# A change to a kernel

A Trainium2 kernel in Tile. Each change is traced through the code before it is run; then its result is given, and at the end why.

## The inputs

From the reference program:

~~~python
D_MODEL = 1024
BATCH = 1
SEQ = 512
DEPTH = 2
CTX_LEN = 256
GRID_W = 64
POOL_WIDTH = D_MODEL // 4
POOL_WINDOWS = (2, 4, 8, 16)
POOL_GROUP = POOL_WIDTH // len(POOL_WINDOWS)
SGU_WIDTH = D_MODEL // 4
SGU_HEADS = 4
SGU_HEAD_DIM = SGU_WIDTH // SGU_HEADS
SGU_CHUNK = 128
ATTN_WIDTH = D_MODEL - POOL_WIDTH - SGU_WIDTH
HEAD_DIM = 64
N_HEADS = ATTN_WIDTH // HEAD_DIM
N_KV_HEADS = 2
KV_GROUP = N_HEADS // N_KV_HEADS
KV_WIDTH = N_KV_HEADS * HEAD_DIM
Q_BLOCK = 128
ROPE_THETA = 10000.0
ROPE_AXIS_FREQS = HEAD_DIM // 4
MIX_WIDTH = POOL_WIDTH + SGU_WIDTH + ATTN_WIDTH
OFF_POOL = 0
OFF_U = OFF_POOL + POOL_WIDTH
OFF_V = OFF_U + SGU_WIDTH
OFF_Q = OFF_V + SGU_WIDTH
OFF_K = OFF_Q + ATTN_WIDTH
OFF_VAL = OFF_K + KV_WIDTH
IN_WIDTH = OFF_VAL + KV_WIDTH
N_EXPERTS = 16
EXPERT_FF = D_MODEL
EC_CAPACITY_FACTOR = 2
DN_ALPHA = (2 * DEPTH) ** 0.25
DN_BETA = (8 * DEPTH) ** -0.25
LN_EPS = 1e-6
kernel_name = "hybrid_pool_sgu_gqa_ec_moe_deepnorm"
~~~

The reference program's inputs, by name, type and shape:

~~~text
x: float32 [1, 512, 1024]
c: float32 [1, 1024]
ctx: float32 [1, 256, 1024]
c_ctx: float32 [1024]
w_mod: float32 [2, 1024, 6144]
b_mod: float32 [2, 6144]
w_in: float32 [2, 1024, 1536]
pool_w: float32 [2, 4, 64, 64]
pool_scale: float32 [2, 256]
sgu_g: float32 [2, 4, 64]
sgu_w: float32 [2, 4, 128, 128]
sgu_b: float32 [2, 4, 128]
q_g: float32 [2, 64]
k_g: float32 [2, 64]
w_out: float32 [2, 1024, 1024]
ln1_g: float32 [2, 1024]
ln1_b: float32 [2, 1024]
w_router: float32 [2, 1024, 16]
w1: float32 [2, 16, 1024, 1024]
w3: float32 [2, 16, 1024, 1024]
w2: float32 [2, 16, 1024, 1024]
ln2_g: float32 [2, 1024]
ln2_b: float32 [2, 1024]
~~~

## The kernel

This version passes the check below. Parts that the changes do not touch are left out, as marked.

~~~python
import math
from contextlib import ExitStack
import numpy as np
import concourse.bass as bass
import concourse.tile as tile
from concourse import mybir
F32 = mybir.dt.float32
F32R = mybir.dt.float32r
I32 = mybir.dt.int32
U32 = mybir.dt.uint32
AF = mybir.ActivationFunctionType
OP = mybir.AluOpType
AX = mybir.AxisListType
PSUM = bass.MemoryType.PSUM
D = 1024
KC = 8
S = 512
C = 256
LT, CT = 4, 2
DEPTH = 2
HD = 64
NE = 16
FF = 1024
CAPL, CAPC = 64, 32
CAPS, REPS = (CAPL, CAPC), (2, 4)
EPS = 1e-6
ALPHA = float((2 * DEPTH) ** 0.25)
QK_SCALE = HD ** -0.5
GRID_W = 64
WINDOWS = (2, 4, 8, 16)
HEAD_ORDER = (0, 4, 1, 5, 2, 6, 3, 7)
MIXER = {"s2": (2, 2), "po": (1, 1), "bk": (3, 1)}
RING = 4
ORD = -1
SPARE = 2
RING2, RING3 = (6, 4), (8, 6)
LAG = 2
def step(gens, n=1):
    while n and gens:
        if next(gens[0], None):
            n -= 1
        else:
            gens.pop(0)
class Net:
    def __init__(self, tc, a, out):
        self.tc, self.nc, self.a, self.out = tc, tc.nc, a, out
        self.n = 0
        self.es = ExitStack()
        self.es.enter_context(tc.manual_schedule(engines={mybir.EngineType.SP}))
    def pool(self, name, side=None, space=None, stack=None):
        kw = {}
        if space is not None:
            kw["space"] = space
        else:
            kw["reuse_waits"] = "tile"
        if side is not None:
            kw["side"] = side
        self.n += 1
        return (stack or self.es).enter_context(self.tc.tile_pool(name=f"{name}{self.n}", bufs=1, **kw))
    def T(self, pool, shape, tag, dt=F32, bufs=None):
        self.n += 1
        return pool.tile(list(shape), dt, name=f"{tag}_{self.n}", tag=tag, bufs=bufs)
    def P(self, tag):
        return self.T(self.ps, self.banks[tag][1], tag, bufs=self.banks[tag][0])
    def psum(self, stack, **banks):
        self.banks = {t: (n, [128, 512 * b]) for t, (n, b) in banks.items()}
        self.ps = self.pool("ps", space=PSUM, stack=stack)
    def tap(self, name, ap):
        if name in self.a: self.nc.gpsimd.dma_start(self.a[name], ap)
    def load_half(self, name, *sel):
        src = self.a[name]
        for i in sel[:-2]:
            src = src[i]
        c, h = sel[-2:]
        w = self.T(self.ring, [128, 2048], "ring", bufs=RING).rearrange("p (k f) -> p k f", f=512)
        self.nc.sync.dma_start(w, src[512 * h:512 * h + 512, c:c + 512].rearrange("(k p) f -> p k f", p=128))
        return [w[:, k, :] for k in range(4)]
    def load_cols(self, *sel):
        return self.load_half(*sel, 0) + self.load_half(*sel, 1)
    def setup(self):
        nc, a, tc = self.nc, self.a, self.tc
        self.const = self.pool("const", side="left")
        self.small = self.pool("small", side="left")
        self.ring = self.pool("ring", side="left")
        cst = self.const
        def load(name, shape):
            t = self.T(cst, shape, name)
            nc.scalar.dma_start(t, a[name])
            return t
        self.sil = load("cc", [128, KC, 32])
        self.ident = load("ident", [128, 128])
        nc.scalar.activation(self.sil, self.sil, AF.Silu)
        self.mh = self.T(cst, [128, 16], "mh")
        nc.vector.memset(self.mh, -0.5)
        self.bcol = self.T(cst, [128, DEPTH, 48], "bcol")
        nc.gpsimd.dma_start(self.bcol, a["b_cols"])
        self.selb = self.T(cst, [128, 2, 128], "selb")
        nc.gpsimd.dma_start(self.selb, a["selb"])
        self.part = self.T(cst, [128, 2], "partcols")
        nc.gpsimd.dma_start(self.part, a["partcols"])
        self.xbuf = tc.dram_tile([S + C, D], F32, name="xbuf")
        self.tab, self.acc = {}, {}
        for l in range(DEPTH):
            for s in range(0 if l == DEPTH - 1 else 2):
                n, rep = ((LT, 2), (CT, 4))[s]
                self.tab[l, s] = tc.dram_tile([128 * n * rep, D // rep], F32, name=f"tab{l}{s}")
                self.acc[l, s] = tc.dram_tile([128 * n * rep, D // rep], F32, name=f"acc{l}{s}")
    def tokens(self, t, s):
        return t.rearrange("(t p h) f -> t p (h f)", p=128, h=(2, 4)[s])
    def mod_group(self, l, g, wm=None):
        nc, a = self.nc, self.a
        kind, half = divmod(g, 2)
        wm = wm or self.load_cols("w_mod", l, 512 * g)
        ps = self.P("bk")
        for k in range(KC):
            t = k % 4
            nc.tensor.matmul(ps[32 * t:32 * t + 32, :], self.sil[:, k, :], wm[k], start=k < 4, stop=k >= 4)
        if kind in (2, 5):
            part = self.T(self.small, [128, 512], "gpart", bufs=2)
            nc.scalar.activation(part, ps, AF.Copy)
            nc.gpsimd.dma_start(part[2:3, :], a["b_mod"][l:l + 1, g * 512:(g + 1) * 512])
            self.gpart[l, kind, half] = part
            return
        part = self.T(self.small, [128, 512], "mpart", bufs=1)
        nc.scalar.activation(part, ps, AF.Copy)
        if (l, kind) not in self.cols:
            self.cols[l, kind] = self.T(self.small, [128, KC, 2], f"cols{l}{kind}", bufs=1)
        dst = self.cols[l, kind][:, 4 * half:4 * half + 4, :]
        pt = self.P("bk")
        for c in range(4):
            nc.tensor.transpose(pt[:, 128 * c:128 * c + 128], part[:, 128 * c:128 * c + 128], self.ident)
        nc.vector.tensor_reduce(
            dst, pt.rearrange("p (c t s) -> p c s t", t=4, s=32)[:, :, 0:2, :], axis=AX.X, op=OP.add)
        nc.vector.tensor_add(dst, dst, self.bcol[:, l, 4 * g:4 * g + 4, None].to_broadcast([128, 4, 2]))
        if kind in (1, 4):
            nc.vector.tensor_scalar(dst, dst, 1.0, None, op0=OP.add)
    def rstd(self, ss, n, scale, tag):
        nc = self.nc
        v = self.T(self.small, [128, n], tag + "v", bufs=4)
        nc.vector.tensor_scalar(v, ss, scale, EPS, op0=OP.mult, op1=OP.add)
        r = self.T(self.small, [128, n], tag + "r", bufs=4)
        nc.gpsimd.tensor_tensor(r, v, self.mh[:, :n], op=OP.pow)
        return r
    def normalized(self, src, dst, st=None):
        nc = self.nc
        if st is None:
            st = self.T(self.small, [128, 2, 6], "lnst", bufs=4)
            for c in range(2):
                nc.vector.bn_stats(st[:, c], src[:, 512 * c:512 * c + 512])
        m, r = self.moments(st)
        nc.scalar.activation(dst, src, AF.Identity, bias=self.shift(m, r), scale=r)
    def moments(self, st):
        nc = self.nc
        mv = self.T(self.small, [128, 2], "lnmv", bufs=4)
        nc.vector.bn_aggr(mv, st)
        return mv[:, 0:1], self.rstd(mv[:, 1:2], 1, 1.0, "ln")
    def shift(self, m, r):
        nb = self.T(self.small, [128, 1], "lnnb", bufs=4)
        self.nc.vector.scalar_tensor_tensor(nb, m, -1.0, r, op0=OP.mult, op1=OP.mult)
        return nb
    def split(self, src, hi, lo):
        nc = self.nc
        nc.scalar.activation(hi, src, AF.Copy)
        nc.vector.tensor_sub(lo, src, hi.bitcast(F32))
    def mm3(self, ps, ahi, alo, bhi, blo, start, stop):
        nc = self.nc
        nc.tensor.matmul(ps, ahi, bhi, start=start, stop=False)
        nc.tensor.matmul(ps, ahi, blo, start=False, stop=False)
        nc.tensor.matmul(ps, alo, bhi, start=False, stop=stop)
    def mixer(self, l, xs, left, prev):
        nc, a = self.nc, self.a
        last = l == DEPTH - 1
        NT = LT + CT
        streams = [(0, 0, LT)] + ([] if last else [(1, LT, CT)])
        both = [(0, 0, LT), (1, LT, CT)]
        pre_stack = ExitStack()
        pre = self.pool("pre", side=self.B, stack=pre_stack)
        xh = {}
        def fetch(t):
            if xs is None:
                xh[t] = self.T(pre, [128, D], "xh", bufs=NT)
                nc.sync.dma_start(xh[t], a["x"][128 * t:128 * t + 128] if t < LT
                                  else a["ctx"][128 * (t - LT):128 * (t - LT) + 128])
        def norm(t):
            if xs is None:
                self.normalized(xh[t], xh[t])
            else:
                xh[t] = self.T(pre, [128, D], "xh", bufs=NT)
                self.normalized(xs[t], xh[t])
        raw0 = {}
        def half0(h):
            if h == 0:
                for t in range(LT):
                    fetch(t)
                for t in range(LT):
                    norm(t)
            if l == 0:
                self.mod_group(l, 2 + h)
            if h == 0:
                for t in range(LT, NT):
                    fetch(t)
            if l == 0:
                self.mod_group(l, h)
            if h == 0:
                for t in range(LT, NT):
                    norm(t)
            for k, w in enumerate(self.load_half("w_in", l, 0, 0, h)):
                raw0[4 * h + k] = w
            if h == 1 and l > 0:
                for t in range(NT):
                    nc.sync.dma_start(self.xbuf[128 * t:128 * t + 128], xs[t])
        half0(0)
        sh1, sc1 = self.cols[l, 0], self.cols[l, 1]
        mx = self.pool("mx", side=self.A, stack=left)
# ... lines 215 to 219 left out
        def columns(k):
            if k == 4:
                half0(1)
            for s, t0, n in both:
                ps = self.P("bk")
                for i in range(n):
                    nc.tensor.transpose(ps[:, 128 * i:128 * i + 128], xh[t0 + i][:, 128 * k:128 * k + 128], self.ident)
# ... lines 227 to 232 left out
        def project(g, raw, prepare, evacuate):
# ... lines 234 to 237 left out
            for k in range(KC):
# ... lines 239 to 243 left out
                for t in toks:
# ... lines 245 to 247 left out
                    elif k == 0 and t >= LT:
                        pss[t] = self.P("po" if t == LT else "bk")
                    n = 256 if (last and t >= LT) else 512
                    tk = slice(128 * t, 128 * t + 128)
# ... lines 252 to 254 left out
        def plain(dst):
            def evacuate(t, ps, n):
                if t % 2:
                    nc.scalar.activation(dst[:, t, :n], ps[:, :n], AF.Copy)
                else:
                    nc.vector.tensor_copy(dst[:, t, :n], ps[:, :n])
            return evacuate
        at = {}
        def evac0(t, ps, n):
            if t == 0:
                self.tap(f"hT{l}", hc.bitcast(F32))
                self.tap(f"hTl{l}", hcl.bitcast(F32))
                pre_stack.close()
                prev.close()
                at.update(self.at_tiles(l, at_stack))
            plain(at["Z0"])(t, ps, n)
        project(0, raw0, columns, evac0)
        pool, Z0, kT, qkg, rt = at["pool"], at["Z0"], at["kT"], at["qkg"], at["rt"]
        def put(k, cols, src):
            nc.scalar.activation(hc[:, k, cols], src, AF.Copy)
            nc.vector.tensor_sub(hcl[:, k, cols], src, hc[:, k, cols].bitcast(F32))
        def keys():
# ... lines 277 to 301 left out
            for h in range(2):
                for x in range(2):
                    for s, t0, n in both:
                        pt = self.P("bk")
                        for i in range(n):
                            nc.tensor.transpose(pt[:, 128 * i:128 * i + 128],
# ... lines 308 to 310 left out
        def plain(dst):
            def evacuate(t, ps, n):
                n = n if isinstance(n, slice) else slice(0, n)
                src = ps[:, :n.stop - n.start]
                if t % 2:
                    nc.scalar.activation(dst[:, t, n], src, AF.Copy)
                else:
                    nc.vector.tensor_copy(dst[:, t, n], src)
            return evacuate
        def pooling(s, t0, n):
            for cch in range(2):
                ps = self.P("bk")
                for i in range(n):
                    src = [(i, 0 if i == 0 else (2 if i == n - 1 else 1))]
                    if i > 0:
                        src.append((i - 1, 3))
                    if i < n - 1:
                        src.append((i + 1, 4))
                    for m, (ti, blk) in enumerate(src):
                        for h in range(2):
                            g = 2 * cch + h
# ... lines 332 to 336 left out
                yield True
                po = self.P("bk")
                nc.tensor.matmul(po[:, :128 * n], at["pw"][:, cch, :], p1[:, :128 * n], start=True, stop=True)
                nc.vector.tensor_scalar(Z0[:, t0:t0 + n, 256 + 128 * cch:384 + 128 * cch],
# ... lines 341 to 343 left out
        def pooled(s, t0, n):
            for cch in range(2):
                src = Z0[:, t0:t0 + n, 256 + 128 * cch:384 + 128 * cch]
                c = slice(128 * t0, 128 * (t0 + n))
                hi = hc[:, cch, c].rearrange("p (t c) -> p t c", c=128)
                nc.scalar.activation(hi, src, AF.Copy)
                yield True
                nc.gpsimd.tensor_sub(hcl[:, cch, c].rearrange("p (t c) -> p t c", c=128), src, hi.bitcast(F32))
        def gating(s, t0, n):
# ... lines 353 to 378 left out
            for h in range(4):
                ps = self.P("bk")
                p3 = ps[:, :64 * n].rearrange("p (c d) -> p c d", d=64)
                nc.tensor.matmul(p3, at["sw"][:, h, :], v[:, :, 64 * h:64 * h + 64], start=True, stop=True)
# ... lines 383 to 386 left out
            for cch in range(2):
                pt = self.P("bk")
                for i in range(n):
                    nc.tensor.transpose(pt[:, 128 * i:128 * i + 128], at["ge"][:, t0 + i, 128 * cch:128 * cch + 128],
# ... lines 391 to 393 left out
        def queries(t, qT, zq):
# ... lines 395 to 422 left out
            for b in range(2):
                pt = self.P("bk")
                for c in range(4):
                    nc.tensor.transpose(pt[:, 128 * c:128 * c + 128],
# ... lines 427 to 431 left out
        def ahead(k):
            step(early, 5)
        others = []
        if l == 0:
# ... lines 436 to 443 left out
        def evac1(t, ps, n):
            if "zq" not in at:
                step(early, 100)
                at["zq"] = self.T(pool, [128, NT, 512], "zq", bufs=1)
            plain(at["zq"])(t, ps, n)
        project(1, raw1, lambda k: step(early, 1), evac1)
        zq = at["zq"]
        ge = at["ge"] = self.T(pool, [128, NT, 512], "x12")
# ... lines 452 to 457 left out
        def evac2(t, ps, n):
            nc.scalar.activation(ge[:, t, :], ps, AF.Gelu_apprx_tanh)
        project(2, self.load_cols("w_in", l, 2, 0), ahead, evac2)
        step(early, 1000)
        wl_stack.close()
        def mods(m):
            self.mod_group(*m)
            yield True
# ... lines 466 to 470 left out
        self.attention(l, at, qT, put, back, LT if last else NT)
        step(back, 1000)
        NN = 512 if last else 768
        self.tap(f"kT{l}", kT.bitcast(F32))
# ... lines 475 to 479 left out
    def attention(self, l, at, qT, put, back, tiles):
# ... lines 481 to 491 left out
        def scores(i):
# ... lines 493 to 495 left out
            sp = self.P("s2")
            for m, (j, h) in enumerate(hs):
                for b0 in range(0, nk, 512):
                    b1 = min(nk, b0 + 512)
# ... lines 500 to 502 left out
            mx = self.T(self.small, [128, 4], "am", bufs=4)[:, :n]
            nc.vector.tensor_reduce(mx, sp[:, :nk * n].rearrange("p (m k) -> p m k", k=nk), axis=AX.X, op=OP.max)
            nm = self.T(self.small, [128, 4], "anm", bufs=4)[:, :n]
            nc.vector.tensor_scalar(nm, mx, -QK_SCALE, None, op0=OP.mult)
# ... lines 507 to 509 left out
        def exps(i):
            t, hs = work[i]
            nk = 768 if t < LT else C
            sp, nm = state.pop(i)
            for m, (j, h) in enumerate(hs):
                nc.scalar.activation(pbuf[:, i % 3, nk * m:nk * m + nk], sp[:, nk * m:nk * m + nk], AF.Exp,
                                     bias=nm[:, m:m + 1], scale=QK_SCALE, accum_out=zs[t][:, j, h:h + 1])
        def turns(i):
# ... lines 518 to 521 left out
            for b0 in range(0, n, 512):
                b1 = min(n, b0 + 512)
                pt = self.P("bk")
                for c in range(b0, b1, 128):
                    nc.tensor.transpose(pt[:, c - b0:c - b0 + 128], pbuf[:, i % 3, c:c + 128], self.ident)
# ... lines 527 to 539 left out
        def values(i, pTs, hs, c0, c1, c2, nc_):
            t = work[i][0]
            if t not in po:
                po[t] = self.P("po")
            for b in range(0, len(hs), 2):
                for c in range(c1, c2):
                    for pT, (j, h) in zip(pTs[b:b + 2], hs[b:b + 2]):
                        nc.tensor.matmul(po[t][64 * h:64 * h + 64, 128 * j:128 * j + 128],
                                         Z0[:, c0 + c, 128 + 64 * h:192 + 64 * h], pT[:, 128 * c:128 * c + 128],
                                         start=c == 0, stop=c == nc_ - 1)
        def scales(t):
            rz = self.T(self.small, [128, 4, 2], "arz", bufs=2)
            nc.vector.reciprocal(rz, zs[t])
            pt = self.P("bk")
            for j in range(4):
                for h in range(2):
                    nc.tensor.matmul(pt[64 * h:64 * h + 64, 128 * j:128 * j + 128],
                                     rz[:, j, h:h + 1].to_broadcast([128, 64]), self.ident, start=True, stop=True)
            state["b", t] = self.T(pool, [128, 512], "zt", bufs=3)
            nc.scalar.activation(state["b", t], pt, AF.Copy)
        def finish(t):
            b = state.pop(("b", t))
            nc.vector.tensor_mul(b, po.pop(t), b)
            put(slice(4, 8), slice(128 * t, 128 * t + 128), b.rearrange("p (j q) -> p j q", j=4))
# ... lines 564 to 568 left out
        for i in range(n + 4):
# ... lines 570 to 577 left out
            for t in range(tiles):
                end = max(m for m in range(n) if work[m][0] == t)
                if i == end:
                    scales(t)
                if i == end + (2 if t < LT else 1):
                    finish(t)
            step(back)
    def at_tiles(self, l, at_stack):
        nc, a = self.nc, self.a
        NT = LT + CT
        pool = self.pool("at", side=self.B, stack=at_stack)
        at = {"pool": pool}
        def load(name, shape, src):
            at[name] = self.T(pool, shape, name)
            nc.gpsimd.dma_start(at[name], src)
# ... lines 593 to 608 left out
    def output(self, l, hc, hcl, streams, keep, ex):
# ... lines 610 to 617 left out
        def ready(half):
            raw = self.load_cols("w_out", l, 512 * half)
            for k in range(KC):
                whi = self.T(op, [128, 512], "whi", F32R, bufs=8)
                wlo = self.T(op, [128, 512], "wlo", F32R, bufs=8)
                self.split(raw[k], whi, wlo)
                parts[half, k] = whi, wlo
# ... lines 625 to 630 left out
        for s in range(ns):
            gb = self.T(op, [128, D], f"g1{s}")
            for half in range(2):
                ps = self.P("bk")
                nc.tensor.matmul(ps, self.selb[:, s, :], self.gpart[l, 2, half], start=True, stop=True)
                nc.scalar.activation(gb[:, 512 * half:512 * half + 512], ps, AF.Copy)
# ... lines 637 to 652 left out
        stats = {t: self.T(oh, [128, 2, 6], f"ost{t}") for t in toks}
        def product(half, t):
            ps = self.P("s2")[:, :512] if half and t % 2 else self.P("bk")
            tk = slice(128 * t, 128 * t + 128)
            for k in range(KC):
                whi, wlo = parts[half, k]
                self.mm3(ps, hc[:, k, tk], hcl[:, k, tk], whi, wlo, k == 0, k == KC - 1)
            s = 0 if t < LT else 1
            hs = slice(512 * half, 512 * half + 512)
            tmp = self.T(op, [128, 512], "otmp", bufs=2)
            nc.vector.tensor_mul(tmp, ps, g1[s][:, hs])
            nc.vector.scalar_tensor_tensor(res[t][:, hs], res[t][:, hs], ALPHA, tmp, op0=OP.mult, op1=OP.add)
            nc.vector.bn_stats(stats[t][:, half], res[t][:, hs])
        n2s, h2s, pls = {}, {}, {}
        def norm(t):
            s, i = (0, t) if t < LT else (1, t - LT)
            self.normalized(res[t], res[t], stats[t])
            nc.gpsimd.tensor_mul(res[t], res[t], lg)
            nc.vector.tensor_add(res[t], res[t], lb)
            self.tap(f"res{l}_{t}", res[t])
            n2 = n2s[t] = self.T(keep, [128, D], f"nn{t}") if last else self.T(oh, [128, D], "nn", bufs=3)
            self.normalized(res[t], n2)
            if not last:
                nc.gpsimd.dma_start(self.tokens(self.tab[l, s], s)[i], n2)
        def turn(t):
            s, i = (0, t) if t < LT else (1, t - LT)
            h2T = h2s[t] = self.T(oh, [128, KC, 128], "h2T", bufs=2)
            for b in range(2):
                pt = self.P("bk")
                for c in range(4):
                    k = 4 * b + c
                    nc.tensor.transpose(pt[:, 128 * c:128 * c + 128], n2s[t][:, 128 * k:128 * k + 128], self.ident)
                for c in range(4):
                    k = 4 * b + c
                    pin = pt[:, 128 * c:128 * c + 128]
                    if c != 3:
                        nc.scalar.activation(h2T[:, k, :], pin, AF.Identity, bias=sh2[:, k, s:s + 1],
                                             scale=sc2[:, k, s:s + 1])
                    else:
                        nc.vector.tensor_scalar(h2T[:, k, :], pin, sc2[:, k, s:s + 1], sh2[:, k, s:s + 1],
                                                op0=OP.mult, op1=OP.add)
            nc.scalar.activation(res[t], res[t], AF.Copy, scale=ALPHA)
            if not last:
                nc.gpsimd.dma_start(self.tokens(self.acc[l, s], s)[i], res[t])
# ... lines 697 to 709 left out
        for t in toks:
            product(0, t)
        ready(1)
        for g in (10, 11):
            self.mod_group(l, g)
        g2 = [self.T(keep, [128, 512 >> s], f"g2{i}") for i, s in enumerate((0, 0) if last else range(ns))]
        def gates2():
            for i, g in enumerate(g2):
                s, flip = (0, i) if last else (i, 0)
                ps = self.P("bk")
                rep, n = (2, 4)[s], (512, 256)[s]
                w = 128 // rep
                for r in range(rep):
                    o = w * (rep - 1 - r if flip else r)
                    nc.tensor.matmul(ps[o:o + w, :n], self.selb[:, s, :w],
                                     self.gpart[l, 5, n * r // 512][:, n * r % 512:n * r % 512 + n],
                                     start=True, stop=True)
                nc.scalar.activation(g, ps[:, :n], AF.Copy)
        route, routers = {}, []
        nt = len(toks)
        for m in range(nt + LAG + 1):
            if m < nt:
                product(1, m)
                if m == nt - 1:
                    op_stack.close()
                    self.ring2 = self.pool("ring2", side=self.B, stack=ex)
                norm(m)
                if m == 2:
                    gates2()
            if m >= LAG and m - LAG < nt:
                turn(m - LAG)
            if m > LAG:
                score(m - LAG - 1)
            if m == LT + LAG:
                routers.append(self.router(keep, logits[0], LT, 0, route, "bk", last))
                step(routers)
            step(routers, 2)
        step(routers, 100)
        self.late = [] if last else [self.router(keep, logits[1], CT, 1, route, "tr")]
        oh_stack.close()
        return route, g2, n2s, res
    def router(self, keep, lgt, n, s, route, bank, pairs=False):
        nc = self.nc
        N = 128 * n
        cap = CAPL if s == 0 else CAPC
        rep = 128 // cap
        mx = self.T(self.small, [128, n], f"rm{s}", bufs=1)
        nc.vector.tensor_reduce(mx, lgt, axis=AX.X, op=OP.max)
        nc.vector.tensor_sub(lgt, lgt, mx[:, :, None].to_broadcast([128, n, NE]))
        nc.scalar.activation(lgt, lgt, AF.Exp)
        sm = self.T(self.small, [128, n], f"rs{s}", bufs=1)
        nc.vector.tensor_reduce(sm, lgt, axis=AX.X, op=OP.add)
        nc.vector.reciprocal(sm, sm)
        nc.vector.tensor_mul(lgt, lgt, sm[:, :, None].to_broadcast([128, n, NE]))
        pa = self.P(bank)
        for i in range(n):
            nc.tensor.transpose(pa[:NE, 128 * i:128 * i + 128], lgt[:, i, :], self.ident)
        cur = self.T(keep, [128, 512], "aff", bufs=2)[:NE]
        nc.vector.tensor_copy(cur[:, :N], pa[:NE, :N])
        yield True
        vals = self.T(self.small, [NE, rep, cap], f"rv{s}", bufs=1)
        idx = self.T(self.small, [NE, cap], f"ri{s}", U32, bufs=1)
        idf = self.T(self.small, [NE, rep, cap], f"rf{s}", bufs=1)
        for r in range(cap // 8):
            v8 = vals[:, 0, 8 * r:8 * r + 8]
            nc.vector.max(v8, cur[:, :N])
            nc.vector.max_index(idx[:, 8 * r:8 * r + 8], v8, cur[:, :N])
            if r < cap // 8 - 1:
                nxt = self.T(keep, [128, 512], "aff", bufs=2)[:NE]
                nc.vector.match_replace(nxt[:, :N], v8, cur[:, :N], -1.0)
                cur = nxt
            yield True
        for q in range(rep):
            nc.vector.tensor_copy(idf[:, q, :], idx)
            if q:
                nc.scalar.activation(vals[:, q, :], vals[:, 0, :], AF.Copy)
        pi = self.P(bank)
        nc.tensor.matmul(pi[:, :NE], idf.rearrange("e r c -> e (r c)"), self.ident[:NE, :NE], start=True, stop=True)
        nc.tensor.matmul(pi[:, NE:2 * NE], vals.rearrange("e r c -> e (r c)"), self.ident[:NE, :NE],
                         start=True, stop=True)
        if pairs:
            rows = self.T(keep, [128, 2, NE // 2], "slots")
            for r in range(2):
                p = slice(64 * r, 64 * r + 64)
                for x in range(2):
                    nc.vector.tensor_copy(rows[p, x], pi[p, (r + x) % 2:NE:2])
        else:
            rows = self.T(keep, [128, NE], f"rows{s}", I32)
            nc.vector.tensor_scalar(rows, pi[:, :NE], float(rep), self.part[:, s:s + 1], op0=OP.mult, op1=OP.add)
        gates = self.T(keep, [128, NE], f"gates{s}")
        nc.vector.tensor_copy(gates, pi[:, NE:2 * NE])
        route[s] = rows, gates
        if not pairs: self.tap(f"rows{self.l}{s}", rows)
        self.tap(f"gates{self.l}{s}", gates)
    def weight_stream(self, l, hold):
        nc, a = self.nc, self.a
        rings = [(self.ring, "ring", RING), (self.ring2, "ring2", RING2[l]), (self.ring3, "ring3", RING3[l])]
        turns = [r for r in rings for _ in range(r[2])]
        count = [0]
        def weights(name, e):
            res = []
            for q in range(4):
                pool, tag, n = turns[count[0] % len(turns)]
                t = self.T(pool, [128, 2048], tag, bufs=n)
                if hold and count[0] == RING + RING2[l]:
                    hold(t)
                count[0] += 1
                w = t.rearrange("p (k f) -> p k f", f=1024)
                nc.sync.dma_start(w, a[name][l, e, 256 * q:256 * q + 256].rearrange("(k p) f -> p k f", p=128))
                res += [w[:, 0], w[:, 1]]
            return res
        return weights
    def product(self, w, outs, stat, middle=None, flip=False, between=()):
        steps = []
        for q in range(5):
            if q < 4 and 0 in outs:
                steps += [(0, 2 * q), (0, 2 * q + 1)]
            if q > 0 and 1 in outs:
                steps += [(1, 2 * q - 2), (1, 2 * q - 1)]
        for m, (s, k) in enumerate(steps):
            if m == len(steps) // 2 and middle:
                middle()
            cap, rep = CAPS[s], REPS[s]
            n = 1024 // rep
            for t in range(rep):
                o = cap * (rep - 1 - t if flip else t)
                self.nc.tensor.matmul(outs[s][o:o + cap, :], stat[s][:, k, :], w[k][:, n * t:n * t + n],
                                      start=k == 0, stop=k == KC - 1)
            step(between)
    def turned(self, s, src):
        n = 1024 // REPS[s]
        pt = self.P("tr")
        for b in range(n // 128):
            self.nc.tensor.transpose(pt[:, 128 * b:128 * b + 128], src[:, 128 * b:128 * b + 128], self.ident)
        return pt[:, :n].rearrange("p (b r c) -> p r b c", r=REPS[s], c=CAPS[s])
    def hidden(self, s, hid):
        nc = self.nc
        pv = self.turned(s, hid)
        hT = self.T(self.wk, [128, KC, CAPS[s]], f"hT{s}", bufs=2)
        o = hT.rearrange("p (r b) c -> p r b c", b=8 // REPS[s])
        for r in range(REPS[s]):
            if r % 2:
                nc.scalar.activation(o[:, r], pv[:, r], AF.Copy)
            else:
                nc.vector.tensor_copy(o[:, r], pv[:, r])
        return hT
    def experts_last(self, l, route, g2, rows, acc):
        nc = self.nc
        idx, gates = route[0]
        sh2, sc2 = self.cols[l, 3], self.cols[l, 4]
        wk = self.wk
        weights = self.weight_stream(l, None)
        oh, ohT, xT, hid, hT, ys = {}, {}, {}, {}, {}, {}
        def select(j):
            for x in range(2):
                oh[j, x] = self.T(wk, [128, S], f"pick{x}", bufs=2)
                nc.vector.tensor_scalar(oh[j, x], self.iota, idx[:, x, j:j + 1], None, op0=OP.is_equal)
            pt = self.P("tr")
            for t in range(LT):
                nc.tensor.transpose(pt[:, 128 * t:128 * t + 128], oh[j, 0][:, 128 * t:128 * t + 128], self.ident)
            ohT[j] = self.T(wk, [128, S], "pickT", bufs=1)
            nc.scalar.activation(ohT[j], pt, AF.Copy)
        def gather(j):
            xT[j] = self.T(wk, [128, KC, 128], "xT", bufs=2)
            for b in range(2):
                pt = self.P("tr")
                for c in range(4):
                    k = 4 * b + c
                    for t in range(LT):
                        nc.tensor.matmul(pt[:, 128 * c:128 * c + 128], rows[t][:, 128 * k:128 * k + 128],
                                         ohT[j][:, 128 * t:128 * t + 128], start=t == 0, stop=t == LT - 1)
                for c in range(4):
                    k = 4 * b + c
                    pin = pt[:, 128 * c:128 * c + 128]
                    if c % 2:
                        nc.scalar.activation(xT[j][:, k, :], pin, AF.Identity, bias=sh2[:, k, 0:1],
                                             scale=sc2[:, k, 0:1])
                    else:
                        nc.vector.tensor_scalar(xT[j][:, k, :], pin, sc2[:, k, 0:1], sh2[:, k, 0:1],
                                                op0=OP.mult, op1=OP.add)
        def stat(e):
            return {0: xT[e // 2][:, :, 64 * (e % 2):64 * (e % 2) + 64]}
        def first(e, middle):
            h1 = self.P("h")
            self.product(weights("w1", e), {0: h1}, stat(e), middle)
            hid[e] = self.T(wk, [128, 512], "hid", bufs=2)
            nc.scalar.activation(hid[e], h1, AF.Silu)
        def third(e):
            h3 = self.P("h")
            self.product(weights("w3", e), {0: h3}, stat(e))
            nc.vector.tensor_mul(hid[e], hid[e], h3)
        def second(e, between=()):
            j, odd = divmod(e, 2)
            y = self.P("y")
            self.product(weights("w2", e), {0: y}, {0: hT.pop(e)}, None, odd, between)
            if not odd:
                ys[j] = self.T(wk, [128, 2, 512], "y", bufs=2)
            for r in range(2):
                p = slice(64 * r, 64 * r + 64)
                nc.vector.scalar_tensor_tensor(ys[j][p, (r + odd) % 2, :], y[p], gates[p, e:e + 1], g2[odd][p],
                                               op0=OP.mult, op1=OP.mult)
        def scatter(j):
            for t in range(LT):
                for h in range(2):
                    pt = self.P("sc")
                    nc.tensor.matmul(pt, oh[j, h][:, 128 * t:128 * t + 128], ys[j][:, h, :], start=True, stop=True)
                    c = slice(512 * h, 512 * h + 512)
                    nc.vector.tensor_add(acc[t][:, c], acc[t][:, c], pt)
        final, norm = {}, {}
        def base():
            for m, tag in enumerate(("sc", "sc", "h", "h", "tr", "tr", "bk", "y")):
                t, h = divmod(m, 2)
                final[t, h] = self.P(tag)
                nc.tensor.matmul(final[t, h], self.ident, acc[t][:, 512 * h:512 * h + 512], start=True, stop=False)
                yield True
        def total(t):
            j = NE // 2 - 1
            st = self.T(self.small, [128, 2, 6], "lnst", bufs=4)
            for h in range(2):
                nc.tensor.matmul(final[t, h], oh[j, h][:, 128 * t:128 * t + 128], ys[j][:, h, :],
                                 start=False, stop=True)
                nc.vector.bn_stats(st[:, h], final[t, h])
            m, r = self.moments(st)
            yield True
            nb = self.shift(m, r)
            for h in range(2):
                nc.scalar.activation(acc[t][:, 512 * h:512 * h + 512], final[t, h], AF.Identity, bias=nb, scale=r)
            yield True
            halves = [slice(0, 512), slice(512, 1024)]
            for h, c in enumerate(halves):
                (nc.gpsimd if h or t % 2 else nc.vector).tensor_mul(acc[t][:, c], acc[t][:, c], norm["g"][:, c])
            yield True
            for c in halves:
                nc.vector.tensor_add(acc[t][:, c], acc[t][:, c], norm["b"][:, c])
                nc.sync.dma_start(self.out[128 * t:128 * t + 128, c], acc[t][:, c])
            self.tap(f"x{l}_{t}", acc[t])
            yield True
        def turn(e):
            hT[e] = self.hidden(0, hid.pop(e))
        select(0)
        gather(0)
        for e in range(NE + 1):
            if e < NE:
                first(e, (lambda: turn(e - 1)) if e else None)
            else:
                turn(e - 1)
            if e:
                second(e - 1, [base()] if e == NE else ())
            if e == NE:
                stages = [total(t) for t in range(LT)]
                for m in range(LT + 3):
                    for g in stages[max(0, m - 3):m + 1][::ORD]:
                        next(g)
            elif e and e % 2 == 0:
                scatter(e // 2 - 1)
            if e == NE - 1:
                for n, tag, i in (("g", "xT", 2), ("b", "y", 3)):
                    norm[n] = self.T(wk, [128, D], tag, bufs=2)
                    nc.gpsimd.dma_start(norm[n], self.a["ln"][l, i:i + 1].to_broadcast([128, D]))
            if e % 2 == 0 and e + 2 < NE:
                select(e // 2 + 1)
            if e % 2 and e + 1 < NE:
                gather((e + 1) // 2)
            if e < NE:
                third(e)
    def experts(self, l, route, streams, g2):
        nc = self.nc
        ids = [s for s, _, _ in streams]
        caps, reps = CAPS, REPS
        sh2, sc2 = self.cols[l, 3], self.cols[l, 4]
        wk = self.wk
        weights, product = self.weight_stream(l, lambda t: nc.gpsimd.memset(t[:1, :1], 0.0)), self.product
        xg, xT, hid, hT, h1, h3 = {}, {}, {}, {}, {}, {}
        def gather(e, ids):
            for s in ids:
                xg[e, s] = self.T(wk, [128, 1024 // reps[s]], f"xg{s}", bufs=3)
                nc.gpsimd.indirect_dma_start(
                    out=xg[e, s], out_offset=None, in_=self.tab[l, s],
                    in_offset=bass.IndirectOffsetOnAxis(ap=route[s][0][:, e:e + 1], axis=0))
        def inputs(e, ids):
            for s in ids:
                cap, rep = caps[s], reps[s]
                nb = 8 // rep
                pv = self.turned(s, xg.pop((e, s)))
                xT[e, s] = self.T(wk, [128, KC, cap], f"xT{s}", bufs=2)
                o = xT[e, s].rearrange("p (r b) c -> p r b c", b=nb)
                for r in range(rep):
                    ks = slice(nb * r, nb * r + nb)
                    nc.vector.tensor_mul(o[:, r], pv[:, r], sc2[:, ks, s:s + 1].to_broadcast([128, nb, cap]))
                nc.gpsimd.tensor_add(xT[e, s], xT[e, s], sh2[:, :, s:s + 1].to_broadcast([128, KC, cap]))
        def first(e, w, ids, middle=None):
            for s in ids:
                if s == 0:
                    h1[e, 0] = self.P("h")
                else:
                    c = self.P("c13")
                    h1[e, 1], h3[e, 1] = c[:, :256], c[:, 256:]
            product(w, {s: h1[e, s] for s in ids}, {s: xT[e, s] for s in ids}, middle)
            for s in ids:
                hid[e, s] = self.T(wk, [128, 1024 // reps[s]], f"hid{s}", bufs=2)
                nc.scalar.activation(hid[e, s], h1[e, s], AF.Silu)
        def third(e, w, ids):
            if 0 in ids:
                h3[e, 0] = self.P("h")
            product(w, {s: h3[e, s] for s in ids}, {s: xT[e, s] for s in ids})
            for s in ids:
                nc.vector.tensor_mul(hid[e, s], hid[e, s], h3[e, s])
        def hidden(e):
            for s in ids:
                hT[e, s] = self.hidden(s, hid.pop((e, s)))
        def second(e, w):
            ys = {s: self.P("yc" if s else "y")[:, :1024 // reps[s]] for s in ids}
            product(w, ys, {s: hT[e, s] for s in ids})
            for s in ids:
                rows, gates = route[s]
                y = self.T(wk, [128, 1024 // reps[s]], f"y{s}", bufs=2)
                nc.vector.scalar_tensor_tensor(y, ys[s], gates[:, e:e + 1], g2[s], op0=OP.mult, op1=OP.mult)
                nc.gpsimd.indirect_dma_start(
                    out=self.acc[l, s], out_offset=bass.IndirectOffsetOnAxis(ap=rows[:, e:e + 1], axis=0),
                    in_=y, in_offset=None, compute_op=OP.add)
        gather(0, ids[:1])
        gather(1, ids[:1])
        w1, w3, w2 = [weights(n, 0) for n in ("w1", "w3", "w2")]
        step(self.late, 1)
        inputs(0, ids[:1])
        step(self.late, 2)
        first(0, w1, ids[:1])
        step(self.late, 100)
        gather(0, ids[1:])
        gather(1, ids[1:])
        third(0, w3, ids[:1])
        inputs(0, ids[1:])
        first(0, w1, ids[1:])
        third(0, w3, ids[1:])
        inputs(1, ids)
        gather(2, ids)
        for e in range(1, NE + 1):
            if e < NE:
                first(e, weights("w1", e), ids, lambda: hidden(e - 1))
            else:
                hidden(e - 1)
            second(e - 1, w2 if e == 1 else weights("w2", e - 1))
            if e + 1 < NE:
                inputs(e + 1, ids)
            if e + 2 < NE:
                gather(e + 2, ids)
            if e < NE:
                third(e, weights("w3", e), ids)
    def run(self):
        nc, a = self.nc, self.a
        self.cols, self.gpart = {}, {}
        self.setup()
        xs, prev = None, ExitStack()
        pm = ExitStack()
        self.psum(pm, **MIXER)
        for l in range(DEPTH):
            last = l == DEPTH - 1
            self.l = l
            self.A, self.B = ("left", "right") if l % 2 == 0 else ("right", "left")
            left, keep_stack = ExitStack(), ExitStack()
            hc, hcl, streams = self.mixer(l, xs, left, prev)
            keep = self.pool("keep", side=self.B, stack=keep_stack)
            ex = ExitStack()
            route, g2, rows, acc = self.output(l, hc, hcl, streams, keep, ex)
            left.close()
            pm.close()
            pm = ExitStack()
            if last:
                self.psum(pm, h=(2, 1), bk=(1, 1), y=(1, 1), tr=(2, 1), sc=(2, 1))
            else:
                self.psum(pm, h=(3, 1), c13=(1, 1), y=(1, 1), yc=(1, 1), tr=(2, 1))
            self.wk = self.pool("wk", side=self.A, stack=ex)
            self.ring3 = self.pool("ring3", side=self.A, stack=ex)
            with self.tc.manual_schedule():
                if last:
                    self.experts_last(l, route, g2, rows, acc)
                else:
                    self.experts(l, route, streams, g2)
            ex.close()
            keep_stack.close()
            pm.close()
            if last:
                break
            pm, prev = ExitStack(), ExitStack()
            self.psum(pm, **MIXER)
            fin = self.pool("fin", side=self.A, stack=prev)
            mods = [(l + 1, g) for g in (4, 5, 6, 7, 8, 9)]
            wm = [self.load_cols("w_mod", l, 512 * g) for l, g in mods[:2]]
            ms = {}
            toks = [(s, t, t - t0) for s, t0, n in streams for t in range(t0, t0 + n)]
            for s, t, i in toks:
                ms[t] = self.T(fin, [128, D], f"m{t}")
                nc.sync.dma_start(ms[t], self.tokens(self.acc[l, s], s)[i])
            lg = self.T(fin, [128, D], "lg")
            nc.scalar.dma_start(lg, a["ln"][l, 2:3].to_broadcast([128, D]))
            lb = self.T(fin, [128, D], "lb")
            nc.scalar.dma_start(lb, a["ln"][l, 3:4].to_broadcast([128, D]))
            xs = {}
            for s, t, i in toks:
                x = xs[t] = ms[t]
                self.normalized(x, x)
                nc.gpsimd.tensor_mul(x, x, lg)
                nc.vector.tensor_add(x, x, lb)
                self.tap(f"x{l}_{t}", x)
                if len(mods) > SPARE:
                    self.mod_group(*mods.pop(0), wm.pop(0) if wm else None)
            self.spare = mods
        self.es.close()
def body(tc, a, out):
    Net(tc, a, out).run()
def shape_constants():
    f = np.float32
    t = np.arange(S)
    inv = (f(10000.0) ** (-np.arange(16, dtype=f) / f(16))).astype(f)
    ang = np.concatenate([(t // GRID_W).astype(f)[:, None] * inv, (t % GRID_W).astype(f)[:, None] * inv], axis=1)
    cos, sin = np.cos(ang).astype(f), np.sin(ang).astype(f)
    rope = np.stack([np.concatenate([cos, cos], 1), np.concatenate([-sin, sin], 1)])
    rope = np.ascontiguousarray(rope.reshape(2, LT, 128, 64).transpose(2, 0, 1, 3))
    band = np.zeros((128, 4, 5, 128), f)
    L = 384
    for g, w in enumerate(WINDOWS):
        m = np.zeros((L, L), f)
        for i in range(L):
            lo, hi = max(0, i - w // 2), min(L, i + w // 2)
            m[lo:hi, i] = f(1.0) / f(hi - lo)
            m[i, i] -= f(1.0)
        band[:, g, 0] = m[0:128, 0:128]
        band[:, g, 1] = m[128:256, 128:256]
        band[:, g, 2] = m[256:384, 256:384]
        band[:, g, 3] = m[0:128, 128:256]
        band[:, g, 4] = m[256:384, 128:256]
    selb = np.zeros((128, 2, 128), f)
    for s in range(2):
        selb[s::32, s] = 1.0
        selb[2, s] = 1.0
    part = np.stack([np.arange(128) // CAPL, np.arange(128) // CAPC], 1).astype(f)
    return {"rope": rope, "band": band, "selb": selb, "partcols": part, "ident": np.eye(128, dtype=f),
            "iota": np.arange(S, dtype=f)[None]}
def layouts(i):
    f = np.float32
    o = shape_constants()
    o["x"] = i["x"][0]
    o["ctx"] = i["ctx"][0]
    cc = np.zeros((128, KC, 32), f)
    cc[:, :, 0] = i["c"][0].reshape(KC, 128).T
# ... lines 1155 to 1178 left out
    o["w_router"] = wr
    for n in ("w1", "w3", "w2"):
        o[n] = i[n]
    return {k: np.ascontiguousarray(v) for k, v in o.items()}
def kernel(**inputs):
# ... lines 1184 to 1187 left out
    for name, v in layouts({k: np.asarray(v) for k, v in inputs.items()}).items():
        arrays[f"in_{name}"] = v
        args[name] = nc.dram_tensor(f"in_{name}", v.shape, mybir.dt.from_np(v.dtype), kind="ExternalInput").ap()
    out = nc.dram_tensor("out_0", (S, D), F32, kind="ExternalOutput").ap()
# ... lines 1192 to 1196 left out
~~~

## The check

Each version is built for the chip and then run in the instruction-level simulator with its race detector on. The run must end, and the outputs must be finite and agree with the reference within bounds. A version can fail by a data race, a semaphore race, a deadlock, NaN or inf, wrong values, a read of memory that it has not written, or a refusal by the build. The simulator fills memory that was never written with NaN and refuses most reads of bytes that still belong to an earlier tile. Tile gives a tile its slot at its first write; tiles of one tag take their slots in the order in which the code first writes them, while other ready work may be reordered; a deadlock over slots is found when the kernel is built.

## Change 1, to the kernel above

~~~diff
--- before.py
+++ after.py
@@ -31,7 +31,6 @@
 HEAD_ORDER = (0, 4, 1, 5, 2, 6, 3, 7)
 MIXER = {"s2": (2, 2), "po": (1, 1), "bk": (3, 1)}
 RING = 4
-ORD = -1
 SPARE = 2
 RING2, RING3 = (6, 4), (8, 6)
 LAG = 2
@@ -894,9 +893,9 @@
             self.product(weights("w1", e), {0: h1}, stat(e), middle)
             hid[e] = self.T(wk, [128, 512], "hid", bufs=2)
             nc.scalar.activation(hid[e], h1, AF.Silu)
-        def third(e):
+        def third(e, between=()):
             h3 = self.P("h")
-            self.product(weights("w3", e), {0: h3}, stat(e))
+            self.product(weights("w3", e), {0: h3}, stat(e), between=between)
             nc.vector.tensor_mul(hid[e], hid[e], h3)
         def second(e, between=()):
             j, odd = divmod(e, 2)
@@ -916,8 +915,8 @@
                     c = slice(512 * h, 512 * h + 512)
                     nc.vector.tensor_add(acc[t][:, c], acc[t][:, c], pt)
         final, norm = {}, {}
-        def base():
-            for m, tag in enumerate(("sc", "sc", "h", "h", "tr", "tr", "bk", "y")):
+        def base(n, *tags):
+            for m, tag in enumerate(tags, n):
                 t, h = divmod(m, 2)
                 final[t, h] = self.P(tag)
                 nc.tensor.matmul(final[t, h], self.ident, acc[t][:, 512 * h:512 * h + 512], start=True, stop=False)
@@ -954,11 +953,12 @@
             else:
                 turn(e - 1)
             if e:
-                second(e - 1, [base()] if e == NE else ())
+                second(e - 1, [base(3, "tr", "tr", "h", "h")] if e == NE else ())
             if e == NE:
+                step([base(7, "y")])
                 stages = [total(t) for t in range(LT)]
                 for m in range(LT + 3):
-                    for g in stages[max(0, m - 3):m + 1][::ORD]:
+                    for g in stages[max(0, m - 3):m + 1][::-1]:
                         next(g)
             elif e and e % 2 == 0:
                 scatter(e // 2 - 1)
@@ -971,7 +971,7 @@
             if e % 2 and e + 1 < NE:
                 gather((e + 1) // 2)
             if e < NE:
-                third(e)
+                third(e, [base(0, "sc", "sc", "bk")] if e == NE - 1 else ())
     def experts(self, l, route, streams, g2):
         nc = self.nc
         ids = [s for s, _, _ in streams]
~~~

### Trace

1. The diff, hunk by hunk.
 - Hunk 1 removes the constant `ORD = -1`. No buffer.
 - Hunk 2 gives `third` a `between` argument and hands it to `self.product`. It touches the matmul stream into an "h" bank.
 - Hunk 3 turns `base()` into `base(n, *tags)` with `enumerate(tags, n)`. It touches the indices of `final` and the PSUM tags.
 - Hunk 4 makes `second(15)` carry `base(3, "tr", "tr", "h", "h")`, adds `step([base(7, "y")])` after it, and writes `[::-1]` in the stage loop.
 - Hunk 5 makes `third(15)` carry `base(0, "sc", "sc", "bk")`.

2. The name `ORD`. The printed lines read it once, in `[::ORD]`, which becomes `[::-1]`, the same value. Some lines of other methods are left out, so a read there cannot be checked. In the printed code no read remains.

3. Indices of `final`. `base(0, "sc", "sc", "bk")` gives m = 0, 1, 2, so `divmod(m, 2)` yields (0,0), (0,1), (1,0). `base(3, ...)` gives m = 3 to 6: (1,1) in tr, (2,0) in tr, (2,1) in h, (3,0) in h. `base(7, "y")` gives (3,1). All eight keys that `total(t)` reads for t = 0..3 and h = 0, 1 are made, each once. Banks: sc 2, bk 1, tr 2, h 2, y 1, which is the whole of `self.psum(pm, h=(2, 1), bk=(1, 1), y=(1, 1), tr=(2, 1), sc=(2, 1))`.

4. Does every generator get enough steps? In `product` with outs {0}, q = 0..3 gives two steps each and q = 4 none, so 8 steps. `step(between)` runs once per step with n = 1. For `third(15)`, steps 1, 2, 3 each emit one base matmul; at step 4 `next(gens[0], None)` returns None and the generator is popped; steps 5 to 8 see an empty list. For `second(15)`, four are emitted and step 5 pops. `step([base(7, "y")])` runs one `next`, which emits its matmul and yields True. Nothing is left unemitted. For e below 15 the argument is `()`, and `while n and gens` does nothing. The keyword `between=between` matches the signature, with `middle=None` and `flip=False` as before.

5. Is `acc[0]` complete when `third(15)` reads it? `scatter(e // 2 - 1)` runs at even e: e = 2 gives j = 0, e = 8 gives j = 3, e = 14 gives j = 6. So pairs 0 to 6 are added into `acc` before e = 15 starts. At e = 16 the `if e == NE` branch is taken, so `scatter(7)` never runs, and pair 7 comes in through `total`: `j = NE // 2 - 1`. The earlier reads of `acc[0]` and of `acc[1][:, 0:512]` therefore see the same data as the later ones did. The dependency on the VectorE adds is a tracked tile access, ordered by a semaphore.

6. The sc slots. `scatter(6)` uses eight "sc" tiles, and each is read by `nc.vector.tensor_add(acc[t][:, c], acc[t][:, c], pt)`. The two base tiles are the next first writes on that tag, so they wait for the last two adds. Those adds are emitted at e = 14 and wait on the matmuls of e = 14, not on anything after `third(15)`. Could a later "sc" request want a slot that `final` holds? The only other requester is `scatter`, and its last call is at e = 14. No cycle arises.

7. The bk bank. Inside `experts_last` no other printed line asks for "bk"; the router took its bank in the earlier pool, which `pm.close()` ended before this one was opened. The slot is free at `third(15)`.

8. Does opening groups during `third(15)` harm another group? The banks written afterwards are h (the rest of h3), tr (`turn(15)`), y (`second(15)`), then tr and h by base. None is sc or bk. The Trainium skill's PSUM page states that `first_mm` clears only the bank holding the output, on the quadrants written. Thus the bits of sc and bk stay set until `total` adds with `start=False`. The interleaving of h3's quarter outputs with base matmuls stays in separate banks.

9. Within h3 itself: `start=k == 0` for t = 0, 1 writes partitions 0-63 and 64-127, different quadrants, both before the first `step(between)`. The interleaved matmul uses `self.ident` as its stationary operand, and each matmul call names its own stationary operand, so nothing relies on one being retained.

10. The tr slots. At e = 16 `turn(15)` comes first and takes one tr tile, read by the copies of `hidden`. `second(15)` then asks for two more. The other slot held `turn(14)`'s tile, whose copies were needed by `second(14)`. The second request waits for `turn(15)`'s copies, which the matmuls of `second(15)` already need through `hT.pop(e)`. Had both tr slots been used in `third(15)`, `turn(15)` would have lacked a bank; the diff keeps tr after it.

11. The h slots. `first(15)` holds h1, read by the Silu, and `third(15)` holds h3, read by `nc.vector.tensor_mul(hid[e], hid[e], h3)`. Both reads precede the transposes of `turn(15)` by data. At `second(15)` both slots are free, and no `first` or `third` follows.

12. The y slot, with one buffer. `second(15)` takes y and ends with two `scalar_tensor_tensor` reads. `step([base(7, "y")])` now comes after those in the code, so the release is emitted before the new first write. TensorE waits for VectorE; VectorE's reads wait only on y's matmuls, already earlier on TensorE, and on `ys[7]`, which `second(14)` allocated. Is there a cycle through base(3,...) preceding? Those wait on reads from steps 10 and 11. None.

13. WAR on `acc`: `nc.scalar.activation(acc[t][...], final[t, h], ...)` overwrites `acc[t]` after reading `final[t, h]`, whose matmul chain includes the base read of that half. Order holds by data.

14. Stage loop: `stages[max(0, m - 3):m + 1][::-1]` for m = 0..6 gives each generator four `next` calls, and `total` has four yields, so no StopIteration. At m = 0 it reads (0,0) and (0,1); at m = 3, (3,0) and (3,1), all opened beforehand.

15. `norm` tiles: "g" takes the older xT slot (`xT[6]`, last read in `third(13)`) and "b" the older y slot (`ys[6]`, read by `scatter(6)`). Both are requested before `third(15)`, and the base matmuls read neither. `xT[7]`, which `third(15)` reads, is in the other slot.

16. Weighing: no fault found. The riskiest new access is the pair of groups opened in sc during `third(15)`, needing complete `acc[0]` and no later "sc" user; it is closed by `elif e and e % 2 == 0:` together with the `e == NE` branch. The forecast is a pass, the remaining doubt being an unseen use of `ORD`.

Verdict before the run: it passes the check (chance of passing: 95 in 100).

### Result

The version passed the check.

## Why change 1 passed

A near version deadlocked:

~~~text
DeadlockException: Deadlock detected!
Tile y_2324_12273 (needed by I-12274, InstMatmult from kernel.py::922) is waiting for a slot of tag 'y' of pool 'ps1904' (bufs=1); all of that tag's slots are held by y_2315_12246.
If the tiles on a line above must be live at the same time, raise bufs= for their tag or give some of them another tag.
  line 1194, in kernel: with tile.TileContext(nc) as tc:
~~~

From that version to this one:

~~~diff
--- before.py
+++ after.py
@@ -894,7 +894,7 @@
             hid[e] = self.T(wk, [128, 512], "hid", bufs=2)
             nc.scalar.activation(hid[e], h1, AF.Silu)
-        def third(e):
+        def third(e, between=()):
             h3 = self.P("h")
-            self.product(weights("w3", e), {0: h3}, stat(e))
+            self.product(weights("w3", e), {0: h3}, stat(e), between=between)
             nc.vector.tensor_mul(hid[e], hid[e], h3)
         def second(e, between=()):
@@ -916,6 +916,6 @@
                     nc.vector.tensor_add(acc[t][:, c], acc[t][:, c], pt)
         final, norm = {}, {}
-        def base():
-            for m, tag in enumerate(("sc", "sc", "bk", "tr", "tr", "h", "h", "y")):
+        def base(n, *tags):
+            for m, tag in enumerate(tags, n):
                 t, h = divmod(m, 2)
                 final[t, h] = self.P(tag)
@@ -946,5 +946,4 @@
         def turn(e):
             hT[e] = self.hidden(0, hid.pop(e))
-        bases = [base()]
         select(0)
         gather(0)
@@ -955,6 +954,7 @@
                 turn(e - 1)
             if e:
-                second(e - 1, bases if e == NE else ())
+                second(e - 1, [base(3, "tr", "tr", "h", "h")] if e == NE else ())
             if e == NE:
+                step([base(7, "y")])
                 stages = [total(t) for t in range(LT)]
                 for m in range(LT + 3):
@@ -971,8 +971,6 @@
             if e % 2 and e + 1 < NE:
                 gather((e + 1) // 2)
-            if e == NE - 1:
-                step(bases, 3)
             if e < NE:
-                third(e)
+                third(e, [base(0, "sc", "sc", "bk")] if e == NE - 1 else ())
     def experts(self, l, route, streams, g2):
         nc = self.nc
~~~

The place most likely to break was the single `y` bank, since `y=(1, 1)`. `second(15)` accumulates into it over eight product steps, k = 0 to 7, and VectorE reads it only afterwards in `scalar_tensor_tensor`. `step([base(7, "y")])` stands after those reads, so the new first write waits only on work already placed ahead of it.

In the near version `step(bases, 3)` consumed sc, sc and bk before `third(15)`. Five tags were left, so `second(e - 1, bases if e == NE else ())` reached `y` at its fifth step, with the matmuls of k = 5, 6 and 7 still to come. The base matmul needed the slot, the slot needed the VectorE reads, and those needed the six matmuls of these three steps, two per step, queued behind it. The message shows one `y` tile waiting for the slot held by another. The names carry the counter of `T`: after `y_2315` come the four weight tiles and the four base tiles of `second(15)`, and then `y_2324`, so the holder is `second(15)`'s tile.

The passing kernel before the change had eight tags over eight steps, so `y` came after the last product matmul.

The rule is that a new tile on a one-slot tag cannot precede, in fixed engine order, work that the old tile still needs. It comes from the message and the code's `manual_schedule()`. The build found the deadlock, so no program reached a chip.

The trace in hindsight. Step 12 decided it: the `y` request follows the reads of `second(15)`'s tile, and step 4 supplies the count of four base matmuls inside that product.

Step 8 is false in "h3's quarter outputs": `REPS[0]` is 2, so there are two half outputs of 64 partitions, as step 9 itself says. Step 12 is incomplete where it lists only y's matmuls and `ys[7]`: the reads also take `gates` and `g2`, but both were written before the expert loop, so the conclusion stands.

Step 2 left open an unseen use of `ORD`; the pass settles it for the lines this run executed. The near version's message supports the slot reasoning of step 12. The bank order on a chip was not run.

To carry over. When work that opens long-lived PSUM groups is interleaved into a product under a fixed schedule, count the step at which each one-slot tag is requested, and check that the tile holding that slot needs no later matmul on the same engine.
